# Moving the sample-row tail sum to the Pool and Scalar engines and folding the first block's second expert row into the late-row matmuls

A Trainium2 kernel in raw Bass, reviewed for correctness before it was run.

## The reference

~~~python
import jax, jax.numpy as jnp
from jax import lax
import numpy as np
D_MODEL = 1024
BATCH = 1
SEQ = 512
DEPTH = 1
DEC_BATCH = 8
DEC_SEQ = 1
PAST_LEN = 1024
PAGE_SIZE = 128
HEAD_DIM = 64
HEADS_PER_GROUP = 4
ATTN_GROUPS = ((128, 1), (512, 4), (2048, 16))
N_GROUPS = 3
N_ATTN_HEADS = HEADS_PER_GROUP * N_GROUPS
ATTN_WIDTH = N_ATTN_HEADS * HEAD_DIM
ATTN_OUT_WIDTH = HEADS_PER_GROUP * HEAD_DIM
BAND_BLOCK = 128
CONV_WIDTH = D_MODEL // 2
CONV_K = 3
N_EXPERT_GROUPS = 4
EXPERTS_PER_GROUP = 8
N_EXPERTS = N_EXPERT_GROUPS * EXPERTS_PER_GROUP
TOP_K_IN_GROUP = 2
EXPERT_FF = D_MODEL // 4
IN_COLS = 3 * ATTN_WIDTH + 3 * CONV_WIDTH + 2 * D_MODEL
RMS_EPS = 1e-6
kernel_name = 'hybrid_dilated_shortconv_hmoe_step'
def _rmsnorm(x, g):
    x32 = x.astype(jnp.float32)
    y = x32 * lax.rsqrt(jnp.mean(x32 * x32, axis=-1, keepdims=True) + RMS_EPS)
    return (y * g.astype(jnp.float32)).astype(x.dtype)
def _alibi_slopes():
    i = jnp.arange(1, N_ATTN_HEADS + 1, dtype=jnp.float32)
    return (2.0 ** (-8.0 * i / N_ATTN_HEADS)).reshape(N_GROUPS, HEADS_PER_GROUP)
def _dilated_band_attention(q, k, v, slopes, window, dilation):
    b, s, h, dh = q.shape
    n_back = window // dilation
    sub_len = s // dilation
    nblk = -(-sub_len // BAND_BLOCK)
    pad_len = nblk * BAND_BLOCK - sub_len
    def blocks(a):
        a = a.astype(jnp.float32).reshape(b, sub_len, dilation, h, dh)
        a = jnp.pad(a, ((0, 0), (0, pad_len), (0, 0), (0, 0), (0, 0)))
        return a.reshape(b, nblk, BAND_BLOCK, dilation, h, dh)
    def band(a):
        a = jnp.pad(blocks(a), ((0, 0), (1, 0), (0, 0), (0, 0), (0, 0), (0, 0)))
        return jnp.concatenate([a[:, :-1], a[:, 1:]], axis=2)
    qb, kb, vb = blocks(q), band(k), band(v)
    qi = jnp.arange(BAND_BLOCK)
    ki = jnp.arange(2 * BAND_BLOCK) - BAND_BLOCK
    delta = qi[:, None] - ki[None, :]
    key_idx = jnp.arange(nblk)[:, None] * BAND_BLOCK + ki[None, :]
    mask = ((delta >= 0) & (delta <= n_back))[None] & (key_idx >= 0)[:, None, :]
    bias = -slopes[:, None, None] * (delta * dilation).astype(jnp.float32)[None]
    sc = jnp.einsum('bnqrhd,bnkrhd->bnrhqk', qb, kb) * (dh ** -0.5) + bias[None, None, None]
    sc = jnp.where(mask[None, :, None, None], sc, -jnp.inf)
    m = jnp.max(sc, axis=-1, keepdims=True)
    e = jnp.exp(sc - m)
    den = jnp.sum(e, axis=-1, keepdims=True)
    o = jnp.einsum('bnrhqk,bnkrhd->bnqrhd', e / den, vb)
    o = o.reshape(b, nblk * BAND_BLOCK, dilation, h, dh)[:, :sub_len].reshape(b, s, h, dh)
    lse = (m + jnp.log(den))[..., 0].transpose(0, 1, 4, 2, 3)
    lse = lse.reshape(b, nblk * BAND_BLOCK, dilation, h)[:, :sub_len].reshape(b, s, h)
    return o, lse
def _dilated_cached_attention(q, k_new, v_new, kv_buf, slopes, window, dilation):
    buf_len = kv_buf.shape[1]
    t = q.shape[1]
    dh = q.shape[-1]
    offs = dilation * jnp.arange(window // dilation + 1)
    rows = buf_len + jnp.arange(t)[:, None] - offs[None, :]
    valid = rows >= 0
    rows = jnp.maximum(rows, 0)
    k_ext = jnp.concatenate([kv_buf[:, :, 0], k_new], axis=1).astype(jnp.float32)
    v_ext = jnp.concatenate([kv_buf[:, :, 1], v_new], axis=1).astype(jnp.float32)
    kg = k_ext[:, rows]
    vg = v_ext[:, rows]
    sc = (jnp.einsum('bthd,btjhd->bhtj', q.astype(jnp.float32), kg) * (dh ** -0.5)
          - slopes[:, None, None] * offs.astype(jnp.float32)[None, None, :])
    sc = jnp.where(valid[None, None], sc, -jnp.inf)
    m = jnp.max(sc, axis=-1, keepdims=True)
    e = jnp.exp(sc - m)
    den = jnp.sum(e, axis=-1, keepdims=True)
    o = jnp.einsum('bhtj,btjhd->bthd', e / den, vg)
    lse = (m + jnp.log(den))[..., 0].transpose(0, 2, 1)
    return o, lse
def _mix_groups(outs, lses, dtype):
    alpha = jax.nn.softmax(jnp.stack(lses, axis=-1), axis=-1)
    o = jnp.einsum('bthg,bthgd->bthd', alpha, jnp.stack(outs, axis=3))
    return o.reshape(o.shape[0], o.shape[1], ATTN_OUT_WIDTH).astype(dtype)
def _causal_conv(u, prefix, conv_w):
    t = u.shape[1]
    ext = jnp.concatenate([prefix, u], axis=1)
    y = sum(conv_w[j] * ext[:, j:j + t] for j in range(CONV_K))
    return y, ext[:, t:]
def _hier_moe(h, w_rg, b_rg, w_re, b_re, w_gate_e, w_up_e, w_down_e):
    bsz, t, _ = h.shape
    lg = (h @ w_rg).astype(jnp.float32) + b_rg.astype(jnp.float32)
    pg = jax.nn.softmax(lg, axis=-1)
    gidx = jnp.argmax(lg, axis=-1)
    p_top = jnp.take_along_axis(pg, gidx[..., None], axis=-1)
    le = ((h @ w_re).astype(jnp.float32) + b_re.astype(jnp.float32)).reshape(bsz, t, N_EXPERT_GROUPS, EXPERTS_PER_GROUP)
    le_sel = jnp.take_along_axis(le, gidx[..., None, None], axis=2)[..., 0, :]
    top_v, top_i = lax.top_k(le_sel, TOP_K_IN_GROUP)
    w_top = jax.nn.softmax(top_v, axis=-1) * p_top
    inner = jnp.einsum('btk,btke->bte', w_top, jax.nn.one_hot(top_i, EXPERTS_PER_GROUP, dtype=jnp.float32))
    combine = jax.nn.one_hot(gidx, N_EXPERT_GROUPS, dtype=jnp.float32)[..., :, None] * inner[..., None, :]
    combine = combine.reshape(bsz, t, N_EXPERTS).astype(h.dtype)
    a = jnp.einsum('btd,edf->btef', h, w_gate_e)
    b = jnp.einsum('btd,edf->btef', h, w_up_e)
    return jnp.einsum('btef,efd->btd', jax.nn.silu(a) * b * combine[..., None], w_down_e)
def _front(x, c, g_mix, w_ada, b_ada, w_in):
    mod = (jax.nn.silu(c) @ w_ada + b_ada)[:, None, :]
    shift1, scale1, gate1, shift2, scale2, gate2 = jnp.split(mod, 6, axis=-1)
    h = _rmsnorm(x, g_mix) * (1 + scale1) + shift1
    aw, cw = ATTN_WIDTH, CONV_WIDTH
    pts = [aw, 2 * aw, 3 * aw, 3 * aw + cw, 3 * aw + 2 * cw, 3 * aw + 3 * cw, 3 * aw + 3 * cw + D_MODEL]
    q, k, v, b_gate, c_gate, u_in, gate_a, gate_b = jnp.split(h @ w_in, pts, axis=-1)
    bsz, t = x.shape[:2]
    q, k, v = (z.reshape(bsz, t, N_GROUPS, HEADS_PER_GROUP, HEAD_DIM) for z in (q, k, v))
    return (q, k, v), c_gate * u_in, b_gate, gate_a, gate_b, (gate1, shift2, scale2, gate2)
def _back(x, mods, o_attn, o_conv, gate_a, gate_b, w_pa, w_pb, w_o, g_ffn,
          w_rg, b_rg, w_re, b_re, w_gate_e, w_up_e, w_down_e):
    gate1, shift2, scale2, gate2 = mods
    merged = jax.nn.sigmoid(gate_a) * (o_attn @ w_pa) + jax.nn.sigmoid(gate_b) * (o_conv @ w_pb)
    x = x + gate1 * (merged @ w_o)
    h = _rmsnorm(x, g_ffn) * (1 + scale2) + shift2
    return x + gate2 * _hier_moe(h, w_rg, b_rg, w_re, b_re, w_gate_e, w_up_e, w_down_e)
def _prompt_layer(x, c, lw):
    g_mix, w_ada, b_ada, w_in, conv_w, *back = lw
    (q, k, v), u, b_gate, gate_a, gate_b, mods = _front(x, c, g_mix, w_ada, b_ada, w_in)
    slopes = _alibi_slopes()
    s = x.shape[1]
    outs, lses, kv_rows = [], [], []
    for g, (window, dilation) in enumerate(ATTN_GROUPS):
        o, lse = _dilated_band_attention(q[:, :, g], k[:, :, g], v[:, :, g], slopes[g], window, dilation)
        outs.append(o)
        lses.append(lse)
        kv_rows.append(jnp.stack([k[:, :, g], v[:, :, g]], axis=2)[:, s - min(window, s):])
    o_attn = _mix_groups(outs, lses, x.dtype)
    y_conv, conv_state = _causal_conv(u, jnp.zeros_like(u[:, :CONV_K - 1]), conv_w)
    y = _back(x, mods, o_attn, b_gate * y_conv, gate_a, gate_b, *back)
    return y, (*kv_rows, conv_state)
def _sample_layer(x, c, kv_bufs, conv_buf, lw):
    g_mix, w_ada, b_ada, w_in, conv_w, *back = lw
    (q, k, v), u, b_gate, gate_a, gate_b, mods = _front(x, c, g_mix, w_ada, b_ada, w_in)
    slopes = _alibi_slopes()
    outs, lses, kv_rows = [], [], []
    for g, ((window, dilation), kv_buf) in enumerate(zip(ATTN_GROUPS, kv_bufs)):
        o, lse = _dilated_cached_attention(q[:, :, g], k[:, :, g], v[:, :, g], kv_buf, slopes[g], window, dilation)
        outs.append(o)
        lses.append(lse)
        kv_rows.append(jnp.stack([k[:, :, g], v[:, :, g]], axis=2))
    o_attn = _mix_groups(outs, lses, x.dtype)
    y_conv, conv_state = _causal_conv(u, conv_buf, conv_w)
    y = _back(x, mods, o_attn, b_gate * y_conv, gate_a, gate_b, *back)
    return y, (*kv_rows, conv_state)
def setup_inputs(seed: int = 0) -> dict:
    key = jax.random.key(seed)
    ks = jax.random.split(key, 28)
    def nrm(k, shape, scale):
        return scale * jax.random.normal(k, shape, jnp.float32)
    def kv_shape(window):
        return (DEPTH, DEC_BATCH, min(window, PAST_LEN), 2, HEADS_PER_GROUP, HEAD_DIM)
    return {
        'x_prompt': nrm(ks[0], (BATCH, SEQ, D_MODEL), 1.0),
        'x_sample': nrm(ks[1], (DEC_BATCH, DEC_SEQ, D_MODEL), 1.0),
        'cache_kv_w128': nrm(ks[2], kv_shape(ATTN_GROUPS[0][0]), 1.0),
        'cache_kv_w512': nrm(ks[3], kv_shape(ATTN_GROUPS[1][0]), 1.0),
        'cache_kv_w2048': nrm(ks[4], kv_shape(ATTN_GROUPS[2][0]), 1.0),
        'cache_conv': nrm(ks[5], (DEPTH, DEC_BATCH, CONV_K - 1, CONV_WIDTH), 1.0),
        'c_prompt': nrm(ks[6], (BATCH, D_MODEL), 1.0),
        'c_sample': nrm(ks[7], (DEC_BATCH, D_MODEL), 1.0),
        'g_mix': 1.0 + nrm(ks[8], (DEPTH, D_MODEL), 0.02),
        'w_ada': nrm(ks[9], (DEPTH, D_MODEL, 6 * D_MODEL), 0.5 * D_MODEL ** -0.5),
        'b_ada': nrm(ks[10], (DEPTH, 6 * D_MODEL), 0.02),
        'w_in': nrm(ks[11], (DEPTH, D_MODEL, IN_COLS), D_MODEL ** -0.5),
        'conv_w': nrm(ks[12], (DEPTH, CONV_K, CONV_WIDTH), CONV_K ** -0.5),
        'w_pa': nrm(ks[13], (DEPTH, ATTN_OUT_WIDTH, D_MODEL), ATTN_OUT_WIDTH ** -0.5),
        'w_pb': nrm(ks[14], (DEPTH, CONV_WIDTH, D_MODEL), CONV_WIDTH ** -0.5),
        'w_o': nrm(ks[15], (DEPTH, D_MODEL, D_MODEL), D_MODEL ** -0.5),
        'g_ffn': 1.0 + nrm(ks[16], (DEPTH, D_MODEL), 0.02),
        'w_router_group': nrm(ks[17], (DEPTH, D_MODEL, N_EXPERT_GROUPS), D_MODEL ** -0.5),
        'b_router_group': nrm(ks[18], (DEPTH, N_EXPERT_GROUPS), 0.01),
        'w_router_expert': nrm(ks[19], (DEPTH, D_MODEL, N_EXPERTS), D_MODEL ** -0.5),
        'b_router_expert': nrm(ks[20], (DEPTH, N_EXPERTS), 0.01),
        'w_gate_e': nrm(ks[21], (DEPTH, N_EXPERTS, D_MODEL, EXPERT_FF), D_MODEL ** -0.5),
        'w_up_e': nrm(ks[22], (DEPTH, N_EXPERTS, D_MODEL, EXPERT_FF), D_MODEL ** -0.5),
        'w_down_e': nrm(ks[23], (DEPTH, N_EXPERTS, EXPERT_FF, D_MODEL), EXPERT_FF ** -0.5),
        'g_final': 1.0 + nrm(ks[24], (D_MODEL,), 0.02),
    }
def reference(x_prompt, x_sample, cache_kv_w128, cache_kv_w512, cache_kv_w2048, cache_conv,
              c_prompt, c_sample, g_mix, w_ada, b_ada, w_in, conv_w, w_pa, w_pb, w_o, g_ffn,
              w_router_group, b_router_group, w_router_expert, b_router_expert,
              w_gate_e, w_up_e, w_down_e, g_final):
    xp, xs = x_prompt, x_sample
    st_p, st_s = [], []
    for l in range(DEPTH):
        lw = (g_mix[l], w_ada[l], b_ada[l], w_in[l], conv_w[l], w_pa[l], w_pb[l], w_o[l], g_ffn[l],
              w_router_group[l], b_router_group[l], w_router_expert[l], b_router_expert[l],
              w_gate_e[l], w_up_e[l], w_down_e[l])
        xp, sp = _prompt_layer(xp, c_prompt, lw)
        xs, ss = _sample_layer(xs, c_sample, (cache_kv_w128[l], cache_kv_w512[l], cache_kv_w2048[l]),
                               cache_conv[l], lw)
        st_p.append(sp)
        st_s.append(ss)
    y_prompt = _rmsnorm(xp, g_final)
    y_sample = _rmsnorm(xs, g_final)
    p_kv128, p_kv512, p_kv2048, p_conv = (jnp.stack(z) for z in zip(*st_p))
    s_kv128, s_kv512, s_kv2048, s_conv = (jnp.stack(z) for z in zip(*st_s))
    return (y_prompt, y_sample, p_kv128, p_kv512, p_kv2048, p_conv, s_kv128, s_kv512, s_kv2048, s_conv)
_drawn_inputs = setup_inputs
def setup_inputs(seed=0):
    import zlib
    import numpy as np
    out = dict(_drawn_inputs(seed))
    spreads = {}
    factors = {'cache_kv_w128': 4.087,
     'cache_kv_w512': 2.921,
     'g_ffn': 4.638,
     'b_router_group': 8.0,
     'b_router_expert': 8.0,
     'g_final': 2.814}
    for name, (base, spread) in spreads.items():
        noise = np.random.default_rng([zlib.crc32(name.encode()), seed]).standard_normal(out[name].shape)
        drawn = base * np.exp(spread * noise) if base else spread * noise
        out[name] = __import__('jax').numpy.asarray(drawn.astype(out[name].dtype))
    for name, factor in factors.items():
        out[name] = (out[name] * factor).astype(out[name].dtype)
    return out
~~~

## The kernel before

This version passed the check below.

Parts that the change does not touch are left out, as marked.

~~~python
from contextlib import ExitStack
import numpy as np
import concourse.bass as bass
from concourse import mybir
F32 = mybir.dt.float32
F32R = mybir.dt.float32r
I32 = mybir.dt.int32
U32 = mybir.dt.uint32
ALU = mybir.AluOpType
ACT = mybir.ActivationFunctionType
AX = mybir.AxisListType
P = 128
D = 1024
KD = D // P
TP = 512
TS = 8
T = TP + TS
NB = TP // P
HALF = T // 2
G, H, DH = 3, 4, 64
AW = G * H * DH
OW = H * DH
CW = D // 2
CF = CW // P
DIL = (1, 4, 16)
WIN = (128, 512, 2048)
PAST = 1024
SLOPE = (2.0 ** (-8.0 * np.arange(1, G * H + 1) / (G * H))).reshape(G, H)
NG, EG = 4, 8
NE = NG * EG
FF = D // 4
FE = FF // P
EPS = 1e-6
SCALE = DH ** -0.5
BIG = 1e30
SKIP = 4096.0
R = 64
RBITS = R.bit_length() - 1
OVER = 2 * T // (R + 1)
NTILE = NE + OVER
KEYS = tuple(min(w // d, (PAST if w > PAST else w) // d) for w, d in zip(WIN, DIL))
# ... lines 42 to 44 left out
AT = AW // P
ORDER = ([("v", V0 + f, f) for f in range(AT)] + [("k", K0 + f, f) for f in range(AT)]
# ... lines 47 to 50 left out
NQKV = 3 * AT
NCONV = NQKV + 3 * CF
NEARLY = NCONV + 3
TURNED = (2, 4, 5, 7, 2, 4, 5, 2)
WRING = 2
EUN = 4
SLOTS = 6
DSLOTS = 7
YB = 2
LATE = 2
SOON = NE - 4
SHEETS = [(h, s) for h in range(H) for s in range(4)]
PAIRS = [(4 * h + s, 4 * h + 4 + s) for h in range(0, H, 2) for s in range(4)]
NPAIR = len(PAIRS)
CHUNKS = (((0, 0, 0), (0, 1, 0), (0, 1, 1)), ((0, 2, 1), (0, 2, 2), (0, 3, 2), (0, 3, 3)),
# ... lines 66 to 79 left out
def hybrid_step(nc, x_prompt, x_sample, kv0, kv1, kv2, cache_conv, c_prompt, c_sample, g_mix, w_ada0, w_ada, b_ada, w_in,
# ... lines 81 to 83 left out
    with ctx:
        ctx.enter_context(nc.allow_non_contiguous_dma(reason="small vectors"))
        def sem(name):
            return ctx.enter_context(nc.semaphore(name))
# ... lines 88 to 93 left out
        with nc.sbuf_tensor("w_parts", [P, 2, 2, KD, P], F32R) as w_parts, \
                nc.sbuf_tensor("h_parts", [P, 2, KD, T], F32R) as h_parts:
            pass
        near = layout["X"]
        arena = ctx.enter_context(nc.sbuf_tensor("arena", [P, near], F32))
        arena_b = ctx.enter_context(nc.sbuf_tensor("arena_b", [P, at - near], F32))
# ... lines 100 to 183 left out
        own_rows = region("M", y_at, P)
        tail_in = cube(region("M", y_at + P, 3 * DH), 3)
        y64 = cube(region("QK", 3 * D, 4 * DH), 4)
        ssq64 = region("M", y_at + P + 5 * DH, 1)
        xt = cube(region("SPLIT", 16 * D, 4 * D), 4)
        yk = [cube(arena[:, wo0_at + 2 * D * i:wo0_at + 2 * D * (i + 1)], 2) for i in range(2)]
        yk += [cube(region("M", 4 * D * i, 2 * D), 2) for i in range(2)]
        y_over = [cube(region("SPLIT", 4 * D, 4 * D), 4), cube(region("X", 0, 4 * D), 4)]
        ys_over = region("X", 4 * D, D // 2)
# ... lines 193 to 226 left out
        NV = 40
# ... lines 228 to 292 left out
        ps = [ctx.enter_context(nc.psum_tensor(f"bank{i}", [P, 512], F32)) for i in range(8)]
        q_d = nc.dram_tensor("q_scratch", [TS, AW], F32).ap()
        mod_d = nc.dram_tensor("mod_scratch", [1 + TS, 6 * D], F32).ap()
        x_d = nc.dram_tensor("x_scratch", [TP, D], F32).ap()
        xs_d = nc.dram_tensor("xs_scratch", [TS, D], F32).ap()
        h_d = nc.dram_tensor("h_scratch", [2 * T, D // 2], F32).ap()
        y_d = nc.dram_tensor("y_scratch", [4 * T, D // 2], F32).ap()
        yl_d = nc.dram_tensor("y_late_scratch", [4 * T, D // 2], F32).ap()
# ... lines 301 to 364 left out
        s_smo = sem("s_smo")
        s_u = sem("s_u")
        s_cg = sem("s_cg")
        s_yb = sem("s_yb")
        s_ustw = sem("s_ustw")
        s_sig = sem("s_sig")
        s_proj = sem("s_proj")
        s_mrg = sem("s_mrg")
        s_wom = [sem(f"s_wom{i}") for i in range(2)]
        s_x2 = sem("s_x2")
        s_h2 = sem("s_h2")
        s_h2w = [sem(f"s_h2w{i}") for i in range(2)]
        s_h2T = sem("s_h2T")
        s_h2c = sem("s_h2c")
        s_rt = sem("s_rt")
        s_const = sem("s_const")
        s_mem = sem("s_mem")
        s_rank = sem("s_rank")
        s_ohs = sem("s_ohs")
        s_pick = sem("s_pick")
        s_lists = sem("s_lists")
        s_ex = sem("s_ex")
        s_ohw = sem("s_ohw")
        s_wsl = sem("s_wsl")
        s_ov = sem("s_ov")
        s_ovl = sem("s_ovl")
        s_over = sem("s_over")
        s_hg = [sem(f"s_hg{i}") for i in range(EUN)]
        s_gx = sem("s_gx")
        s_sx = sem("s_sx")
        s_t = sem("s_t")
        s_te = sem("s_te")
        s_gu = sem("s_gu")
        s_si = sem("s_si")
        s_am = sem("s_am")
        s_ta = sem("s_ta")
        s_at = sem("s_at")
        s_y = sem("s_y")
        s_ye = sem("s_ye")
        s_sc = [sem(f"s_sc{i}") for i in range(EUN)]
        s_col = sem("s_col")
        s_fct = sem("s_fct")
        s_go = sem("s_go")
        s_moe = sem("s_moe")
        s_t64 = sem("s_t64")
        s_q64 = sem("s_q64")
        s_r64 = sem("s_r64")
        s_yz = sem("s_yz")
        s_late = sem("s_late")
        s_gfin = sem("s_gfin")
        s_added = sem("s_added")
        s_xw = sem("s_xw")
        s_xl = sem("s_xl")
        s_yk = [sem(f"s_yk{i}") for i in range(5)]
        s_res = sem("s_res")
        s_out = sem("s_out")
        s_dve = sem("s_dve")
        s_pool = sem("s_pool")
        plan, batches = [], []
        halves = [(n, s) for n in range(NQKV, NEARLY) for s in range(2)]
        hc = [0]
        def more_halves(k, last=NCONV):
            while k and hc[0] < len(halves) and halves[hc[0]][0] < last:
                plan.append(("half", *halves[hc[0]]))
                hc[0] += 1
                k -= 1
        NS = len(SHEETS)
        for j in range(NPAIR):
            plan.append(("qk", j))
            more_halves(1)
        plan.append(("fold",))
        more_halves(1)
        plan.append(("spread",))
        plan += [("exp", 0), ("exp", 1), ("samples", 0)]
        more_halves(1)
        for i in range(NS):
            if i + 2 < NS:
                plan.append(("exp", i + 2))
            plan.append(("turn", i))
            batches.append(("p", i))
            more_halves(1, NCONV if i < NS - 3 else NEARLY)
            if i:
                plan.append(("pv", i - 1))
            if i in (2, 4):
                plan.append(("samples", i // 2))
            if i in (6, 7, 8):
                plan.append(("qs", i - 6))
            if i in (9, 10, 12, 13, 14):
                plan.append({9: ("exp_s",), 10: ("norm_s",), 12: ("turn_s",), 13: ("pv_s",), 14: ("join_s",)}[i])
        plan.append(("pv", NS - 1))
        plan.append(("turn_u", len(batches)))
        batches.append(("u",))
        more_halves(99, NEARLY)
        QB, PT, PV = (2, 3, 4, 5), (5, 6, 2), (3, 4)
        LATE_BANK = ((0, 1), (2, 3), (4, 7), (5, 6))
        RB = [(4 if i == 0 else i - 1) for i in range(5)]
# ... lines 461 to 480 left out
        def _(sp):
# ... lines 482 to 580 left out
            for i in range(4):
                sp.dma_start(xt[:, i], x_d[i * P:i * P + P]).then_inc(s_xl, 16)
            for j in range(EUN):
                sp.wait_ge(s_sc[j], 16 * len(range(j, NE - LATE, EUN)))
            for i in range(4):
                sp.dma_start(yk[i], y4[i * P:(i + 1) * P]).then_inc(s_yk[i], 16)
                if i == 1:
                    sp.wait_ge(s_y, NE - 4)
# ... lines 589 to 604 left out
            for q, rows_d in enumerate((y4, yl4)):
                for kk in range(2):
                    sp.dma_start(y64[:, 2 * q + kk], rows_d[TP:T, kk].rearrange("b (c d) -> b c d", c=16)
                                 ).then_inc(s_yk[4], 16)
            for i in range(3):
                sp.wait_ge(s_res, i + 1)
                sp.dma_start(yp_v[i], res[:, i]).then_inc(s_out, 16)
            sp.wait_ge(s_res, 4)
            sp.dma_start(ys_v.rearrange("b (c d) -> (b c) d", c=16), tail_in[:, 0]).then_inc(s_out, 16)
            for c in range(2):
                half = slice(512 * c, 512 * (c + 1))
# ... lines 616 to 619 left out
        def _(pool):
# ... lines 621 to 767 left out
                if isinstance(e, int):
                    return lists[:, which, e:e + 1]
                pool.tensor_copy(kept[:, j:j + 1], lists[:, which, bass.ds(e, 1)]).then_inc(s, 1)
                apart(s, e - NE + 1)
                return kept[:, j:j + 1]
            def gather(e, j):
                apart(s_t, e - EUN + 1)
                ix = index_of(e, j, 0, gi, s_gx)
                pool.indirect_dma_start(out=hg[:, j], out_offset=None, in_=h_d,
                                        in_offset=bass.IndirectOffsetOnAxis(ap=ix, axis=0),
                                        bounds_check=last_read, oob_is_err=False).then_inc(s_hg[j], 16)
            def scatter(e, j):
                ix = index_of(e, j, 1, si, s_sx)
                apart(s_ye, e + 1)
                late = not isinstance(e, int) or e >= NE - LATE
                pool.indirect_dma_start(out=yl_d if late else y_d, out_offset=bass.IndirectOffsetOnAxis(ap=ix, axis=0),
                                        in_=ys_over if late and not isinstance(e, int) else ys[:, j % YB], in_offset=None, bounds_check=last_written, oob_is_err=False
                                        ).then_inc(s_sc[j], 16)
            for e in range(EUN):
                gather(e, e)
            for e in range(NE):
                if e + EUN < NE:
                    gather(e + EUN, e % EUN)
                scatter(e, e % EUN)
                if e == 10:
                    link(pool.memset(own_rows, 1.0))
                    for base, sign in ((0, 1), (TS * 2 - 1, -1)):
                        link(pool.affine_select(out=own_rows, in_=own_rows, compare_op=ALU.is_ge, fill=0.0, base=base,
                                                pattern=[[-16 * sign, TS], [0, 16]], channel_multiplier=sign))
                    link(pool.iota(iota_t, pattern=[[1, P]], base=0, channel_multiplier=0,
                                   allow_small_or_imprecise_dtypes=True))
                    pool.engine_nop().then_inc(s_const, 1)
            pool.wait_ge(s_over, 1)
            n_over = pool.value_load(nover[0:1, 0:1], min_val=0, max_val=OVER)
            with pool.If(n_over > 0):
                for j in range(EUN):
                    pool.wait_ge(s_sc[j], 16 * (NE // EUN))
                link(pool.memset(zeros, 0.0))
                clear(yl_d, 0, 4 * TP)
                pool.wait_ge(s_yz, 64)
                with pool.Fori(0, n_over) as o:
                    apart(s_ye, o + NE)
                    gather(o + NE, 0)
                    scatter(o + NE, 0)
                    apart(s_sc[0], 16 * o + (16 * (NE // EUN) + 16))
                pool.engine_nop().then_inc(s_moe, 2)
            for n, i in enumerate((0, 1, 2, 4, 3)):
                pool.wait_ge(s_ms, 10 + n + 1)
                pool.tensor_tensor(rstd[:, i:i + 1], rstd[:, i:i + 1], minus_half, ALU.pow).then_inc(s_rstd, 1)
        logits = [ps[1][:, 448:484]] + [ps[0][:, 64 * n:64 * n + NG + NE] for n in range(1, 5)]
        ranked = [ps[0][:, 0:NE]] + [ps[1][:, NE * n:NE * n + NE] for n in range(1, 5)]
        def copy_h2(act, n):
            r = rows[RB[n]]
            for c in range(2):
                act.wait_ge(s_h2T, 2 * n + c + 1)
                if n and c == 0:
                    act.wait_ge(s_rt, n)
                act.activation(h2T[:, 4 * c:4 * c + 4, 0:r],
                               ps[6 + c][:].rearrange("p (k t) -> p k t", k=4)[:, :, 0:r], ACT.Copy).then_inc(s_h2c, 1)
        @block.scalar
        def _(act):
            act.dma_start(crow[0:1], c_prompt).then_inc(s_c, 16)
            act.dma_start(crow[1:1 + TS], c_sample).then_inc(s_c, 16)
            act.dma_start(ccrow[0:2 * TS], cache_conv[0].rearrange("b j c -> (b j) c")).then_inc(s_c, 16)
            act.dma_start(ccrow[2 * TS:2 * TS + 3], conv_w[0]).then_inc(s_c, 16)
            act.dma_start(g8, g_mix.rearrange("o (k p) -> (o k) p", p=P)).then_inc(s_c, 16)
            act.wait_ge(s_c, 16 * 5)
            act.activation(crow, crow, ACT.Silu).then_inc(s_cond, 1)
            act.wait_ge(s_bz, 1)
            b_v = b_ada[0].rearrange("(g j n) -> g j n", g=3, j=4)
            for j in range(4):
                at = 12 * (j % 2)
                act.dma_start(ada_bias[32 * j:32 * j + 1 + TS, at:at + 4].rearrange("p s n -> p (s n)"),
                              b_v[0, j:j + 1].to_broadcast([1 + TS, 512])).then_inc(s_bada, 16)
            for i in range(5):
                act.wait_ge(s_x[i], 16)
                at_least(act, s_sq, i)
                act.activation(region("VTOK", 0, D, rows[i]),
                               x[0:rows[i], i], ACT.Square, accum_out=ssq[0:rows[i], i:i + 1]).then_inc(s_sq, 1)
            def split(n):
                if n < len(ORDER):
                    act.wait_ge(s_win[n % WRING], 16 * (n // WRING + 1))
                    at_least(act, s_half, 2 * (n - 1))
                    act.activation(w_parts[:, n % 2, 0], ring[:, n % WRING], ACT.Copy).then_inc(s_whi, 1)
            def feature(n, s):
                kind, _, f = ORDER[n]
                if s == 0 and n:
                    split(n + 1)
                if kind in "ub":
                    return
                act.wait_ge(s_half, 2 * n + s + 1)
                src = tile_bank[n][s][:, 0:HALF]
                span = slice(s * HALF, (s + 1) * HALF)
                if kind in "vkq":
# ... lines 862 to 935 left out
            for n, i in enumerate(RB):
                r = rows[i]
                if n:
                    copy_h2(act, n - 1)
                for c, total in enumerate((ssq, mx)):
                    half = slice(512 * c, 512 * (c + 1))
                    act.wait_ge(s_x2, 2 * n + c + 1)
                    act.activation(h2t[0:r, n % 2, half], x[0:r, i, half], ACT.Square, scale=1.0 / 32.0,
                                   accum_out=total[0:r, i:i + 1]).then_inc(s_sq, 1)
            copy_h2(act, 4)
            act.wait_ge(s_ex, 1)
            act.activation(ex, ex, ACT.Exp).then_inc(s_qexp, 1)
            def expert(e, j, last=None):
                b = j % 2
                act.wait_ge(s_t, e + 1)
                at_least(act, s_gu, e - 1)
                act.activation(hTe[:, b], ps[b][:], ACT.Copy).then_inc(s_te, 1)
            def silu_of(e, j):
                b = j % 2
                act.wait_ge(s_gu, e + 1)
                at_least(act, s_am, e - 1)
                act.activation(silu[:, b], ps[2 + b][:, 0:P], ACT.Silu).then_inc(s_si, 1)
            expert(0, 0)
            for e in range(NE):
                if e + 1 < NE and e < SOON:
                    expert(e + 1, e + 1)
                silu_of(e, e)
                if e + 1 < NE and e >= SOON:
                    expert(e + 1, e + 1)
                if e == 12:
                    act.wait_ge(s_xw, 16 * 5)
                    gate_rows = mod_d[1:1 + TS, 5 * D:6 * D].rearrange("b (c d) -> b c d", c=16)
                    gain = g_final.rearrange("(o c d) -> o c d", o=1, c=16).to_broadcast([TS, 16, DH])
                    act.dma_start(tail_in[:, 0], xs_d.rearrange("b (c d) -> b c d", c=16)).then_inc(s_t64, 16)
                    act.dma_start(tail_in[:, 1], gate_rows).then_inc(s_t64, 16)
                    act.dma_start(tail_in[:, 2], gain).then_inc(s_t64, 16)
            act.wait_ge(s_over, 1)
            n_over = act.value_load(nover[0:1, 0:1], min_val=0, max_val=OVER)
            with act.If(n_over > 0):
                with act.Fori(0, n_over) as o:
                    expert(o + NE, 0)
                    silu_of(o + NE, 0)
                act.wait_ge(s_moe, 1)
            for i in range(3):
                act.wait_ge(s_x2, 10 + i + 1)
                act.activation(res[:, i], xt[:, i], ACT.Square, scale=1.0 / 32.0, accum_out=ssq[:, i:i + 1]).then_inc(s_sq, 1)
            for c, total in enumerate((ssq, mx)):
                half = slice(512 * c, 512 * (c + 1))
                act.wait_ge(s_x2, 14 + c)
                act.activation(res[:, 3, half], xt[:, 3, half], ACT.Square, scale=1.0 / 32.0,
                               accum_out=total[:, 3:4]).then_inc(s_sq, 1)
        @block.vector
        def _(dve):
            own = [0]
            def link(ins):
                own[0] += 1
                ins.then_inc(s_dve, 1)
                dve.wait_ge(s_dve, own[0])
            dve.memset(ada_bias.rearrange("p c n -> p (c n)"), 0.0).then_inc(s_bz, 1)
            link(dve.memset(cvec.rearrange("p k r -> p (k r)"), 0.0))
            dve.wait_ge(s_bias, 2)
            link(dve.tensor_scalar(apart4, delta_i, DIL[2] // DIL[1] - 1, None, ALU.bitwise_and))
            dve.scalar_tensor_tensor(out=nb2, in0=apart4, scalar=-BIG, in1=nb1, op0=ALU.mult, op1=ALU.add
                                     ).then_inc(s_bias, 1)
            dve.wait_ge(s_ident, 1)
            quarter = ident.rearrange("p (j k r) -> p j k r", j=2, k=2)
            dve.tensor_tensor(both_quarters.rearrange("p (j r) -> p j r", j=2), quarter[:, :, 0], quarter[:, :, 1], ALU.add)
            dve.wait_ge(s_cond, 2)
            dve.tensor_copy(cvec[:, :, 0:1 + TS], cube(ps[2][:, 0:KD * 32], KD)[:, :, 0:1 + TS])
            dve.tensor_copy(ccT, cube(ps[3][:, 0:CF * 32], CF)[:, :, 0:19])
            dve.tensor_copy(gmixT, ps[3][:, CF * 32:CF * 32 + KD]).then_inc(s_cond, 1)
            for i in range(5):
                r = rows[i]
                dve.wait_ge(s_sq, i + 1)
                dve.tensor_scalar(rstd[0:r, i:i + 1], ssq[0:r, i:i + 1], 1.0 / D, EPS, ALU.mult, ALU.add).then_inc(s_ms, 1)
                dve.wait_ge(s_rstd, i + 1)
                dve.tensor_scalar(x[0:r, i], x[0:r, i], rstd[0:r, i:i + 1], None, ALU.mult).then_inc(s_xn, 1)
            def split(n):
                if n < len(ORDER):
                    dve.wait_ge(s_whi, n + 1)
                    dve.tensor_tensor(w_parts[:, n % 2, 1], ring[:, n % WRING], w_parts[:, n % 2, 0], ALU.subtract
                                      ).then_inc(s_wlo, 1)
            def ada_out(g):
                dve.wait_ge(s_bada, 128)
                dve.wait_ge(s_adamm, 4 * g + 8)
                dve.tensor_tensor(mods[:, 4 * g:4 * g + 4], cube(ps[6 + g % 2][:], 4), ada_bias[:, 4 * g:4 * g + 4],
                                  ALU.add).then_inc(s_adaev, 1)
            def first_out(j):
                if j == 0:
                    dve.wait_ge(s_bada, 64)
                dve.wait_ge(s_adamm, 4 * j + 4)
                dve.tensor_tensor(mods[:, 0:4], cube(ps[6][:], 4), ada_bias[:, 12 * j:12 * j + 4], ALU.add
                                  ).then_inc(s_adaev, 1)
# ... lines 1029 to 1374 left out
                    extra_places()
                elif e == 2:
                    extra_rows()
                elif e == 7:
                    extra_lists()
                elif e == 14:
                    late_tokens()
            def late_tokens():
                dve.wait_ge(s_const, 2)
                link(dve.tensor_scalar(tok_i, lists[:, 1, NE - LATE:NE], 2, None, ALU.arith_shift_right))
                link(dve.tensor_copy(tok_f, tok_i))
                for n in range(LATE):
                    for b in range(NB):
                        dve.tensor_scalar(token_of[:, n, b * P:(b + 1) * P], iota_t, float(b * P), tok_f[:, n:n + 1],
                                          ALU.add, ALU.is_equal)
            for e in range(NE):
                act_of(e, e)
                if e == 0:
                    dve.wait_ge(s_wsl, 1)
                    link(dve.tensor_copy(per_slot[:, 2, 0:NE], ps[5][:, 0:NE]))
                elif e <= SOON:
                    down_of(e - 1, (e - 1) % EUN, 16 * ((e - 1) // EUN))
                act_turned(e, e)
                factor_of(e, e, column(e))
                overflow(e)
                if SOON <= e < NE - 1:
                    down_of(e, e % EUN, 16 * (e // EUN))
            n_over = dve.value_load(nover[0:1, 0:1], min_val=0, max_val=OVER)
            down_of(NE - 1, (NE - 1) % EUN, 16 * ((NE - 1) // EUN))
            with dve.If(n_over > 0):
                dve.wait_ge(s_sc[2], 16 * (NE // EUN))
                with dve.Fori(0, n_over) as o:
                    act_of(o + NE, 0)
                    act_turned(o + NE, 0)
                    factor_of(o + NE, 0, column(o + NE))
                    down_of(o + NE, 0, 16 * o + 16 * (NE // EUN))
                dve.wait_ge(s_xl, 16 * 6)
                for k in range(2):
                    dve.tensor_tensor(xt, xt, y_over[k], ALU.add).then_inc(s_added, 1)
                    dve.wait_ge(s_added, k + 1)
            def first(i):
                if i == 0:
                    dve.wait_ge(s_xl, 16 * 4)
                dve.wait_ge(s_yk[i], 16)
                link(dve.tensor_tensor(xt[:, i], xt[:, i], yk[i][:, 0], ALU.add))
            def second(i):
                if i == 0:
                    link(dve.tensor_tensor(xt[:, 0], xt[:, 0], yk[0][:, 1], ALU.add))
                dve.wait_ge(s_late, i + 1)
                for c in range(2):
                    half = slice(512 * c, 512 * (c + 1))
                    ins = dve.tensor_tensor(xt[:, i, half], xt[:, i, half], ps[LATE_BANK[i][c]][:], ALU.add)
                    if c or i == 3:
                        ins.then_inc(s_x2, 1)
            def mean_square(n, i):
                dve.wait_ge(s_sq, 15 + i + 1)
                dve.tensor_scalar(rstd[:, i:i + 1], ssq[:, i:i + 1], EPS, None, ALU.add).then_inc(s_ms, 1)
            def normed(n, i, c=slice(0, D)):
                dve.wait_ge(s_rstd, 10 + n + 1)
                dve.scalar_tensor_tensor(out=res[:, i, c], in0=xt[:, i, c], scalar=rstd[:, i:i + 1], in1=gfin_b[:, c],
                                         op0=ALU.mult, op1=ALU.mult).then_inc(s_res, 1)
            def samples_summed():
                dve.wait_ge(s_t64, 48)
                dve.wait_ge(s_yk[4], 64)
                link(dve.tensor_tensor(y64[:, 0:2], y64[:, 0:2], y64[:, 2:4], ALU.add))
                link(dve.tensor_tensor(y64[:, 0], y64[:, 0], y64[:, 1], ALU.add))
                link(dve.tensor_tensor(y64[:, 0], y64[:, 0], tail_in[:, 1], ALU.mult))
                link(dve.tensor_tensor(tail_in[:, 0], tail_in[:, 0], y64[:, 0], ALU.add))
                dve.tensor_tensor_reduce(y64[:, 1], tail_in[:, 0], tail_in[:, 0], 1.0, 0.0, ALU.mult, ALU.add,
                                         ssq64).then_inc(s_q64, 1)
            def samples_mean_square():
                dve.wait_ge(s_r64, 1)
                dve.tensor_scalar(rstd[:, 4:5], ps[4][:, 0:1], 1.0 / D, EPS, ALU.mult, ALU.add).then_inc(s_ms, 1)
            def samples_normed():
                dve.wait_ge(s_rstd, 10 + 4)
                dve.scalar_tensor_tensor(out=tail_in[:, 0], in0=tail_in[:, 0], scalar=rstd[:, 4:5], in1=tail_in[:, 2],
                                         op0=ALU.mult, op1=ALU.mult).then_inc(s_res, 1)
            first(0)
            second(0)
            first(1)
            mean_square(0, 0)
            second(1)
            dve.wait_ge(s_gfin, 16)
            normed(0, 0)
            first(2)
            mean_square(1, 1)
            second(2)
            normed(1, 1)
            samples_summed()
            first(3)
            mean_square(2, 2)
            samples_mean_square()
            second(3)
            normed(2, 2)
            samples_normed()
            dve.wait_ge(s_sq, 20)
            dve.tensor_scalar(rstd[:, 3:4], ssq[:, 3:4], mx[:, 3:4], EPS, ALU.add, ALU.add).then_inc(s_ms, 1)
            for c in range(2):
                normed(4, 3, slice(512 * c, 512 * (c + 1)))
        @block.tensor
        def _(pe):
            pe.wait_ge(s_ident, 1)
            pe.wait_ge(s_cond, 1)
            idn = ident
            for k in range(KD):
                pe.transpose(ps[2][:, 32 * k:32 * k + 1 + TS], crow[:, k * P:(k + 1) * P], idn[0:1 + TS, 0:1 + TS])
            for f in range(CF):
                pe.transpose(ps[3][:, 32 * f:32 * f + 19], ccrow[:, f * P:(f + 1) * P], idn[0:19, 0:19])
            pe.transpose(ps[3][:, 32 * CF:32 * CF + KD], g8, idn[0:KD, 0:KD]).then_inc(s_cond, 1)
            pe.wait_ge(s_cond, 3)
            def ada_step(a):
                pe.wait_ge(s_ada[3], 32 * (a - 3) + 16)
                g, first = a // 4, 2 * (a % 4)
                if a == 4:
                    pe.wait_ge(s_feat, 4)
                elif a == 8:
                    pe.wait_ge(s_tok, 1)
                for k in (first, first + 1):
                    for j in range(4):
                        ins = pe.matmul(ps[6 + g % 2][32 * j:32 * j + 32, :], cvec[:, k],
                                        ada[:, k - first, 512 * j:512 * j + 512],
                                        start=(k == 0), stop=(k == KD - 1), skip_group_check=True)
                ins.then_inc(s_adamm, 1)
            def first_step(half, s):
                if half and s == 3:
                    pe.wait_ge(s_adb, 16)
                else:
                    pe.wait_ge(s_ada[s], 16 + 16 * half)
                if half and s == 0:
                    pe.wait_ge(s_adaev, 1)
                for kk in range(2):
                    for jj in range(2):
                        q = 32 * (2 * jj + kk)
                        ins = pe.matmul(ps[6][q:q + 32, :], cvec[:, 2 * s + kk], ada0[half][s][:, kk, jj],
                                        start=(s == 0), stop=(s == 3), skip_group_check=True)
# ... lines 1510 to 1607 left out
            for what, *a in plan:
# ... lines 1609 to 1696 left out
                elif what == "join_s":
                    pe.wait_ge(s_self, 2)
                    for c in range(2):
                        pe.matmul(ps[7][:, c * TS:(c + 1) * TS], selfs[:, c * P:(c + 1) * P], idn[0:TS, 0:TS],
                                  start=(c == 0), stop=False, skip_group_check=True)
                    for h in range(H):
                        c, p0 = h // 2, DH * (h % 2)
                        ins = pe.matmul(ps[7][p0:p0 + DH, c * TS:(c + 1) * TS], o_own, idn[:, 32 * h:32 * h + TS],
                                        start=False, stop=True, skip_group_check=True)
                    ins.then_inc(s_join, 1)
            pe.wait_ge(s_wp, 32)
# ... lines 1708 to 1743 left out
            def ranks(n):
                pe.wait_ge(s_mem, max(n + 1, 2))
                pe.matmul(ranked[n], ones, past[:, n], start=True, stop=False, skip_group_check=True)
                pe.matmul(ranked[n], upper, member[:, RB[n]], start=False, stop=True, skip_group_check=True).then_inc(s_rank, 1)
            def pick(n):
                i = RB[n]
# ... lines 1750 to 1871 left out
                    gate_up(e, e, e % SLOTS, 32 * (e // SLOTS + 1))
                if e + 1 < NE and e >= SOON:
                    turn_rows(e + 1, e + 1, 16 * ((e + 1) // EUN + 1))
                if e == 0:
                    weigh()
                elif e <= SOON:
                    finish(e - 1)
                turn_act(e, e)
                if SOON <= e < NE - 1:
                    finish(e)
                if e == 7:
                    pe.wait_ge(s_ov, 1)
                    for n, i in enumerate(RB):
                        r = rows[i]
                        for k in range(2):
                            ins = pe.matmul(ps[7][:, 128:128 + 3 * OVER], ov_slot[0:r, i, k],
                                            ov_val[0:r, i, k].rearrange("p v o -> p (v o)"),
                                            start=(n == 0 and k == 0), stop=(n == 4 and k == 1), skip_group_check=True)
                    ins.then_inc(s_ovl, 1)
            pe.wait_ge(s_over, 1)
            used0, down0 = len(range(0, NE, SLOTS)), len(range(0, NE, DSLOTS))
            n_over = pe.value_load(nover[0:1, 0:1], min_val=0, max_val=OVER)
            finish(NE - 1)
            with pe.If(n_over > 0):
                with pe.Fori(0, n_over) as o:
                    turn_rows(o + NE, 0, 16 * o + (16 * (NE // EUN) + 16))
                    gate_up(o + NE, 0, 0, 32 * o + (32 * used0 + 32))
                    turn_act(o + NE, 0)
                    down(o + NE, 0, 0, 16 * o + (16 * down0 + 16))
                pe.wait_ge(s_moe, 1)
            def late_rows(n, i, first):
                e = NE - LATE + n
                pe.wait_ge(s_ye, e + 1)
                for c in range(2):
                    slots = slice(R * c, R * c + R)
                    ins = pe.matmul(ps[LATE_BANK[i][c]][:], token_of[slots, n, i * P:(i + 1) * P], ys[slots, e % YB],
                                    start=first, stop=True, skip_group_check=True)
                return ins
            def second_rows(i):
                pe.wait_ge(s_yk[i], 16)
                for c in range(2):
                    ins = pe.matmul(ps[LATE_BANK[i][c]][:], idn, yk[i][:, 1, 512 * c:512 * c + 512], start=False,
                                    stop=True, skip_group_check=True)
                return ins
            for i in range(3):
                late_rows(0, i, True)
            late_rows(1, 0, False).then_inc(s_late, 1)
            late_rows(1, 1, False)
            second_rows(1).then_inc(s_late, 1)
            late_rows(0, 3, True)
            late_rows(1, 2, False)
            second_rows(2).then_inc(s_late, 1)
            late_rows(1, 3, False)
            second_rows(3).then_inc(s_late, 1)
            pe.wait_ge(s_const, 2)
            pe.wait_ge(s_q64, 1)
            pe.matmul(ps[4][:, 0:1], own_rows, ssq64, start=True, stop=True).then_inc(s_r64, 1)
_OUTS = [(1, TP, D), (TS, 1, D), (1, 1, 128, 2, H, DH), (1, 1, 512, 2, H, DH), (1, 1, 512, 2, H, DH),
         (1, 1, 2, CW), (1, TS, 1, 2, H, DH), (1, TS, 1, 2, H, DH), (1, TS, 1, 2, H, DH), (1, TS, 2, CW)]
def laid_out(t):
    def cached(a, s):
        a = a[0].reshape(TS, -1, s, 2, OW)
        return a.transpose(2, 3, 1, 0, 4).reshape(s, 2, -1, TS * OW)
    def by_rows(a):
        return a.reshape(-1, P, a.shape[-1]).transpose(1, 0, 2).reshape(P, -1)
    w_in = t["w_in"][0].reshape(KD, P, -1, P).transpose(2, 1, 0, 3).reshape(-1, P, D)
    turn = [g * EG + i for i in range(EG) for g in range(NG)]
    gate_up = np.stack([t["w_gate_e"][0], t["w_up_e"][0]], 2).reshape(NE, 2, P, 8 * FF)
    out = {name: t[name] for name in ("x_prompt", "x_sample")}
    for name, s in zip(("cache_kv_w128", "cache_kv_w512", "cache_kv_w2048"), DIL):
        out[name] = cached(t[name], s)
    out |= {name: t[name] for name in ("cache_conv", "c_prompt", "c_sample", "g_mix")}
    first = t["w_ada"][0][:, 0:2 * D].reshape(4, 2, P, 2, 2, 512)
    out["w_ada0"] = first.transpose(4, 0, 2, 1, 3, 5).reshape(2, 4, P, 2 * D)
    out["w_ada"] = t["w_ada"][:, :, 2 * D:]
    out["b_ada"] = t["b_ada"]
    out["w_in"] = w_in[[n for _, n, _ in ORDER]]
    out["conv_w"] = t["conv_w"]
    out["w_pa"], out["w_pb"] = by_rows(t["w_pa"][0]), by_rows(t["w_pb"][0])
    out["w_o"] = np.stack([by_rows(t["w_o"][0][:, 512 * c:512 * c + 512]) for c in range(2)])
    out["g_ffn"] = t["g_ffn"]
    out["w_router"] = by_rows(np.concatenate([t["w_router_expert"][0][:, turn], t["w_router_group"][0]], 1))
    out["b_router"] = np.concatenate([t["b_router_expert"][:, turn], t["b_router_group"]], 1)
    out["w_gate_up"] = gate_up[turn]
    out["w_down"] = t["w_down_e"][0].reshape(NE, FE, P, D).transpose(0, 2, 1, 3).reshape(NE, P, FE * D)[turn]
    out["g_final"] = t["g_final"]
    return out
def kernel(**inputs):
    import concourse.bacc as bacc
    from concourse.bass_utils import run_bass_kernel_spmd
    nc = bacc.Bacc("TRN2", target_bir_lowering=False, num_devices=1)
    arrays, args = {}, []
    for name, a in laid_out({name: np.asarray(a) for name, a in inputs.items()}).items():
        a = np.ascontiguousarray(a)
        arrays[f"in_{name}"] = a
        args.append(nc.dram_tensor(f"in_{name}", a.shape, mybir.dt.from_np(a.dtype), kind="ExternalInput").ap())
    for i, shape in enumerate(_OUTS):
        args.append(nc.dram_tensor(f"out_{i}", shape, F32, kind="ExternalOutput").ap())
# ... lines 1970 to 1973 left out
~~~

## The change

The change takes work off the Vector engine at the end of the kernel. The four small sums that build the sample rows run on Pool, and their sum of squares runs on Scalar through `accum_out`, handed over by a new semaphore `s_sum64`. Block 0's second expert row is now added in PSUM by an identity matmul, as blocks 1 to 3 already did. The late-row matmuls are reordered so that the first two blocks finish early.

~~~diff
--- before.py
+++ after.py
@@ -407,8 +407,9 @@
         s_go = sem("s_go")
         s_moe = sem("s_moe")
         s_t64 = sem("s_t64")
         s_q64 = sem("s_q64")
+        s_sum64 = sem("s_sum64")
         s_r64 = sem("s_r64")
         s_yz = sem("s_yz")
         s_late = sem("s_late")
         s_gfin = sem("s_gfin")
@@ -810,9 +811,18 @@
                     gather(o + NE, 0)
                     scatter(o + NE, 0)
                     apart(s_sc[0], 16 * o + (16 * (NE // EUN) + 16))
                 pool.engine_nop().then_inc(s_moe, 2)
+            def samples_summed():
+                pool.wait_ge(s_t64, 48)
+                pool.wait_ge(s_yk[4], 64)
+                link(pool.tensor_tensor(y64[:, 0:2], y64[:, 0:2], y64[:, 2:4], ALU.add))
+                link(pool.tensor_tensor(y64[:, 0], y64[:, 0], y64[:, 1], ALU.add))
+                link(pool.tensor_tensor(y64[:, 0], y64[:, 0], tail_in[:, 1], ALU.mult))
+                pool.tensor_tensor(tail_in[:, 0], tail_in[:, 0], y64[:, 0], ALU.add).then_inc(s_sum64, 1)
             for n, i in enumerate((0, 1, 2, 4, 3)):
+                if n == 2:
+                    samples_summed()
                 pool.wait_ge(s_ms, 10 + n + 1)
                 pool.tensor_tensor(rstd[:, i:i + 1], rstd[:, i:i + 1], minus_half, ALU.pow).then_inc(s_rstd, 1)
         logits = [ps[1][:, 448:484]] + [ps[0][:, 64 * n:64 * n + NG + NE] for n in range(1, 5)]
         ranked = [ps[0][:, 0:NE]] + [ps[1][:, NE * n:NE * n + NE] for n in range(1, 5)]
@@ -978,8 +988,11 @@
                 act.wait_ge(s_moe, 1)
             for i in range(3):
                 act.wait_ge(s_x2, 10 + i + 1)
                 act.activation(res[:, i], xt[:, i], ACT.Square, scale=1.0 / 32.0, accum_out=ssq[:, i:i + 1]).then_inc(s_sq, 1)
+                if i == 2:
+                    act.wait_ge(s_sum64, 1)
+                    act.activation(y64[:, 1], tail_in[:, 0], ACT.Square, accum_out=ssq64).then_inc(s_q64, 1)
             for c, total in enumerate((ssq, mx)):
                 half = slice(512 * c, 512 * (c + 1))
                 act.wait_ge(s_x2, 14 + c)
                 act.activation(res[:, 3, half], xt[:, 3, half], ACT.Square, scale=1.0 / 32.0,
@@ -1417,10 +1430,8 @@
                     dve.wait_ge(s_xl, 16 * 4)
                 dve.wait_ge(s_yk[i], 16)
                 link(dve.tensor_tensor(xt[:, i], xt[:, i], yk[i][:, 0], ALU.add))
             def second(i):
-                if i == 0:
-                    link(dve.tensor_tensor(xt[:, 0], xt[:, 0], yk[0][:, 1], ALU.add))
                 dve.wait_ge(s_late, i + 1)
                 for c in range(2):
                     half = slice(512 * c, 512 * (c + 1))
                     ins = dve.tensor_tensor(xt[:, i, half], xt[:, i, half], ps[LATE_BANK[i][c]][:], ALU.add)
@@ -1432,17 +1443,8 @@
             def normed(n, i, c=slice(0, D)):
                 dve.wait_ge(s_rstd, 10 + n + 1)
                 dve.scalar_tensor_tensor(out=res[:, i, c], in0=xt[:, i, c], scalar=rstd[:, i:i + 1], in1=gfin_b[:, c],
                                          op0=ALU.mult, op1=ALU.mult).then_inc(s_res, 1)
-            def samples_summed():
-                dve.wait_ge(s_t64, 48)
-                dve.wait_ge(s_yk[4], 64)
-                link(dve.tensor_tensor(y64[:, 0:2], y64[:, 0:2], y64[:, 2:4], ALU.add))
-                link(dve.tensor_tensor(y64[:, 0], y64[:, 0], y64[:, 1], ALU.add))
-                link(dve.tensor_tensor(y64[:, 0], y64[:, 0], tail_in[:, 1], ALU.mult))
-                link(dve.tensor_tensor(tail_in[:, 0], tail_in[:, 0], y64[:, 0], ALU.add))
-                dve.tensor_tensor_reduce(y64[:, 1], tail_in[:, 0], tail_in[:, 0], 1.0, 0.0, ALU.mult, ALU.add,
-                                         ssq64).then_inc(s_q64, 1)
             def samples_mean_square():
                 dve.wait_ge(s_r64, 1)
                 dve.tensor_scalar(rstd[:, 4:5], ps[4][:, 0:1], 1.0 / D, EPS, ALU.mult, ALU.add).then_inc(s_ms, 1)
             def samples_normed():
@@ -1459,9 +1461,8 @@
             first(2)
             mean_square(1, 1)
             second(2)
             normed(1, 1)
-            samples_summed()
             first(3)
             mean_square(2, 2)
             samples_mean_square()
             second(3)
@@ -1914,13 +1915,14 @@
                                     stop=True, skip_group_check=True)
                 return ins
             for i in range(3):
                 late_rows(0, i, True)
-            late_rows(1, 0, False).then_inc(s_late, 1)
-            late_rows(1, 1, False)
-            second_rows(1).then_inc(s_late, 1)
+            for i in range(2):
+                late_rows(1, i, False)
+            for i in range(2):
+                second_rows(i).then_inc(s_late, 1)
+            late_rows(1, 2, False)
             late_rows(0, 3, True)
-            late_rows(1, 2, False)
             second_rows(2).then_inc(s_late, 1)
             late_rows(1, 3, False)
             second_rows(3).then_inc(s_late, 1)
             pe.wait_ge(s_const, 2)
~~~

## The check

The check is the build for the chip, then a run in the instruction-level simulator with its race detector on. The run must end, and the outputs must be finite and agree with the reference within bounds. The ways it can end:

A. it passes
B. a data race: two accesses to the same memory (SBUF, PSUM or DRAM) that nothing orders, a PSUM bank conflict among them
C. a semaphore race: a wait that different increments can meet, or an increment or clear that is not ordered with a wait and can change what the wait sees
D. deadlock or hang: instructions wait on each other for ever, whether the build finds the cycle, the simulator stops, or the run times out
E. NaN or inf turns up in an output or on the way
F. wrong values: finite, but they differ from the reference by more than the check allows
G. a read of memory that was never written or still holds another tile's data, or an access out of bounds
H. the build refuses the kernel: no space, an operand or instruction that the hardware rules do not allow, or a check of the builder such as low-precision accumulation
I. the chip stops the program with an error

## The review, before the run

**Least trusted: Pool's `link` after the conditional.** The new `samples_summed` makes three `link(pool.tensor_tensor(...))` calls after the `with pool.If(n_over > 0):` block. Pool's `link` is in the omitted lines. The Vector version does `own[0] += 1`, increments `s_dve`, and waits for `own[0]`. If Pool's is the same over `s_pool`, the count is a build-time Python number.

Inside the If stands `link(pool.memset(zeros, 0.0))`. It raises `own[0]` when the code is traced, but raises `s_pool` only when the branch runs. Let N be the links before the If. The first link in `samples_summed` is number N+2 and waits for `s_pool >= N+2`. With the branch skipped, only N+1 increments ever occur, so Pool waits for ever.

Before the change no Pool link followed the If, so the mismatch was harmless. Vector code avoids the same trap: its conditional adds use a separate `s_added`, not `link`. The If does not balance counts either.

**Is the branch taken?** There are 520 tokens with two experts each, so 1040 assignments over 32 experts, about 32.5 per expert against R = 64. `g_ffn` times 4.638 scales the token-dependent logits to a spread near 4.8. The router biases are about 0.08, and the shift shared by the prompt tokens adds about 0.3. Loads stay near balanced, with a maximum around 50. So `n_over` should be 0 and the branch skipped.

**What would follow.** `s_sum64` stays 0, and Scalar stops at `act.wait_ge(s_sum64, 1)` after `s_sq` 18. PE stops at `s_q64`, Vector at `s_r64` and SP at the third `s_res`.

**Other waits.** Without that wait there is no cycle. The `y64` loads are issued before SP's `s_res` waits, and `s_t64` reaches 48 from Scalar's three early DMAs. Pool's pow trips still match `s_ms` 11 to 15 in the order 0, 1, 2, 4, 3. `s_sq` still runs 16 to 20, because the new activation increments only `s_q64`.

**PSUM bank 4.** Block 2 uses banks 4 and 7, and the `own_rows` matmul overwrites `ps[4][:, 0:1]`. Its wait on `s_q64` used to follow Vector's `second(2)` in program order. Now Scalar posts `s_q64` after waiting for `s_x2` 13, which `second(2)` posts. Still ordered.

**`tail_in` and `y64`.** Pool's last write is passed on through `s_sum64`. Scalar reads `tail_in[:, 0]` and writes `y64[:, 1]`, whose Pool read was linked earlier. Vector's in-place write in `samples_normed` follows `s_q64`, then `s_r64`. The DMA-loaded `tail_in[:, 2]` reaches Vector through the same chain.

**Late rows.** `late_rows(0, i, True)` opens banks 0 to 4 and 7, and all later `late_rows` and `second_rows` matmuls on them use `start=False`. `s_late` reaches 1 after block 0's second row and 2 after block 1's. It then reaches 3 and 4, matching `dve.wait_ge(s_late, i + 1)`. `second_rows(0)` waits for `s_yk[0]`. Banks 5 and 6 open after `late_rows(1, ...)` has waited for `s_ye` at NE, as before.

**Numerics and operands.** The sum of squares is unscaled, which matches the `1.0 / D` in `samples_mean_square`. The identity add is the one blocks 1 to 3 already use. All Pool operands are SBUF float32, so the Trainium skill's rule (PSUM — Partial Sum Buffer) that GpSimd cannot reach PSUM is kept. `ssq64` is written by `accum_out` before PE reads it.

The remaining doubt is the hidden body of Pool's `link`, and whether the inputs overflow an expert.

Chances: A 11%, B 4%, C 2%, D 78%, E 1%, F 2%, G 1%, H 1%, I 0%.

Forecast: D.

## The result

The version deadlocked.

~~~text
DeadlockException: Deadlock detected!
simulate(): machine quiescent with 29 timeline(s) still parked — deadlock:
  core 0 I-1698: parked on DeviceAcquire { device: Engine { engine: Activation, component: WAIT_STAGE }, role: OTHER, parts: DeviceParts { mask: 65535, mode: 0 } }
  core 0 I-1698: parked on SemWait { wait: SyncWait { sync_type: semaphore, id: 238, ant_name: Some("s_sum64"), wait_mode: sem_ge_imm, wait_value: Some(1), wait_reg: None }, receive_overhead_ns: 8 }
  core 0 I-1700: parked on DeviceAcquire { device: Engine { engine: Activation, component: WAIT_STAGE }, role: OTHER, parts: DeviceParts { mask: 65535, mode: 0 } }
  core 0 I-1702: parked on DeviceAcquire { device: Engine { engine: Activation, component: WAIT_STAGE }, role: OTHER, parts: DeviceParts { mask: 65535, mode: 0 } }
  core 0 I-3101: parked on SemWait { wait: SyncWait { sync_type: semaphore, id: 239, ant_name: Some("s_r64"), wait_mode: sem_ge_imm, wait_value: Some(1), wait_reg: None }, receive_overhead_ns: 7 }
  core 0 I-3103: parked on DeviceAcquire { device: Engine { engine: DVE, component: WAIT_STAGE }, role: OTHER, parts: DeviceParts { mask: 65535, mode: 0 } }
  core 0 I-3104: parked on DeviceAcquire { device: Engine { engine: DVE, component: WAIT_STAGE }, role: OTHER, parts: DeviceParts { mask: 65535, mode: 0 } }
  core 0 I-3106: parked on DeviceAcquire { device: Engine { engine: DVE, component: WAIT_STAGE }, role: OTHER, parts: DeviceParts { mask: 65535, mode: 0 } }
  core 0 I-3108: parked on DeviceAcquire { device: Engine { engine: DVE, component: WAIT_STAGE }, role: OTHER, parts: DeviceParts { mask: 65535, mode: 0 } }
  core 0 I-3110: parked on DeviceAcquire { device: Engine { engine: DVE, component: WAIT_STAGE }, role: OTHER, parts: DeviceParts { mask: 65535, mode: 0 } }
  core 0 I-3112: parked on DeviceAcquire { device: Engine { engine: DVE, component: WAIT_STAGE }, role: OTHER, parts: DeviceParts { mask: 65535, mode: 0 } }
  core 0 I-3114: parked on DeviceAcquire { device: Engine { engine: DVE, component: WAIT_STAGE }, role: OTHER, parts: DeviceParts { mask: 65535, mode: 0 } }
  core 0 I-469: parked on SemWait { wait: SyncWait { sync_type: semaphore, id: 251, ant_name: Some("s_res"), wait_mode: sem_ge_imm, wait_value: Some(3), wait_reg: None }, receive_overhead_ns: 0 }
  core 0 I-7883: parked on DeviceAcquire { device: Engine { engine: PE, component: WAIT_STAGE }, role: OTHER, parts: DeviceParts { mask: 65535, mode: 0 } }
[cut]
~~~

## The repair

A later version passed the same check. Against the failing version:

~~~diff
--- before.py
+++ after.py
@@ -809,21 +809,24 @@
                 with pool.Fori(0, n_over) as o:
                     apart(s_ye, o + NE)
                     gather(o + NE, 0)
                     scatter(o + NE, 0)
                     apart(s_sc[0], 16 * o + (16 * (NE // EUN) + 16))
                 pool.engine_nop().then_inc(s_moe, 2)
             def samples_summed():
                 pool.wait_ge(s_t64, 48)
                 pool.wait_ge(s_yk[4], 64)
-                link(pool.tensor_tensor(y64[:, 0:2], y64[:, 0:2], y64[:, 2:4], ALU.add))
-                link(pool.tensor_tensor(y64[:, 0], y64[:, 0], y64[:, 1], ALU.add))
-                link(pool.tensor_tensor(y64[:, 0], y64[:, 0], tail_in[:, 1], ALU.mult))
+                pool.tensor_tensor(y64[:, 0:2], y64[:, 0:2], y64[:, 2:4], ALU.add).then_inc(s_sum64, 1)
+                pool.wait_ge(s_sum64, 1)
+                pool.tensor_tensor(y64[:, 0], y64[:, 0], y64[:, 1], ALU.add).then_inc(s_sum64, 1)
+                pool.wait_ge(s_sum64, 2)
+                pool.tensor_tensor(y64[:, 0], y64[:, 0], tail_in[:, 1], ALU.mult).then_inc(s_sum64, 1)
+                pool.wait_ge(s_sum64, 3)
                 pool.tensor_tensor(tail_in[:, 0], tail_in[:, 0], y64[:, 0], ALU.add).then_inc(s_sum64, 1)
             for n, i in enumerate((0, 1, 2, 4, 3)):
                 if n == 2:
                     samples_summed()
                 pool.wait_ge(s_ms, 10 + n + 1)
                 pool.tensor_tensor(rstd[:, i:i + 1], rstd[:, i:i + 1], minus_half, ALU.pow).then_inc(s_rstd, 1)
         logits = [ps[1][:, 448:484]] + [ps[0][:, 64 * n:64 * n + NG + NE] for n in range(1, 5)]
         ranked = [ps[0][:, 0:NE]] + [ps[1][:, NE * n:NE * n + NE] for n in range(1, 5)]
         def copy_h2(act, n):
@@ -984,19 +987,19 @@
             with act.If(n_over > 0):
                 with act.Fori(0, n_over) as o:
                     expert(o + NE, 0)
                     silu_of(o + NE, 0)
                 act.wait_ge(s_moe, 1)
             for i in range(3):
                 act.wait_ge(s_x2, 10 + i + 1)
                 act.activation(res[:, i], xt[:, i], ACT.Square, scale=1.0 / 32.0, accum_out=ssq[:, i:i + 1]).then_inc(s_sq, 1)
                 if i == 2:
-                    act.wait_ge(s_sum64, 1)
+                    act.wait_ge(s_sum64, 4)
                     act.activation(y64[:, 1], tail_in[:, 0], ACT.Square, accum_out=ssq64).then_inc(s_q64, 1)
             for c, total in enumerate((ssq, mx)):
                 half = slice(512 * c, 512 * (c + 1))
                 act.wait_ge(s_x2, 14 + c)
                 act.activation(res[:, 3, half], xt[:, 3, half], ACT.Square, scale=1.0 / 32.0,
                                accum_out=total[:, 3:4]).then_inc(s_sq, 1)
         @block.vector
         def _(dve):
             own = [0]
~~~

## Which parts matter

Each of these was run through the same check:

- only the part of the repair at lines 818 to 820 (from `link(pool.tensor_tensor(y64[:, 0:2], y64[:, 0:2], y64[:, 2:4], ALU.add`) of the failing version: failed with a data race ("RaceCondition: Single-core race (core 0) / WRITE(arena_b) without proper synchronization with prior op READ(arena_b) which is Pool instruction #201, but this WRITE is only synchronized with Pool instructions through #200. / Prior Instruction I-937 :  PL TensorTensor wait:S[s_sum64]>=1 out=[dt.float32@arena_b_set+16896:[[24048, 128], [1, 64]]] in=[dt.float32@arena_b_set+16896:[[24048, 128], [1, 64]], dt.float32@arena_b_set+16960:[[24048, 128], [1, 64]]] op=AluOpType.add  update:S[s_sum64]++1")
- only the part of the repair at lines 993 to 993 (from `act.wait_ge(s_sum64, 1)`) of the failing version: deadlocked, as before

## Why

**Where the engines stop.** The message puts Activation at `s_sum64` with `wait_value: Some(1)`, the wait for `s_r64` at 1 in the Vector stream, and the wait for `s_res` at 3 in the SP stream.

In code order the chain runs as follows.
- On SP, the store of `res[:, 2]` comes after `sp.wait_ge(s_res, 3)`. The third increment is Vector's `normed(2, 2)`.
- On Vector, `normed(2, 2)` comes after `samples_mean_square()`, whose first line is `dve.wait_ge(s_r64, 1)`.
- On PE, the `own_rows` matmul that posts `s_r64` comes after `pe.wait_ge(s_q64, 1)`.
- On Scalar, the activation that posts `s_q64` comes after `act.wait_ge(s_sum64, 1)`.
- On Pool, the only post of `s_sum64` is the last `tensor_tensor` of `samples_summed()`, after three `link(...)` calls.

So everything hangs from Pool, which never reaches that last instruction.

**Why Pool stops.** Pool's `link` is in lines left out. The Vector one adds 1 to the Python counter `own[0]`, increments a semaphore by 1, and waits for `own[0]`. If Pool's does the same, the count is fixed when the code is traced.

Before `samples_summed()` in Pool's code stands `with pool.If(n_over > 0):`, containing `link(pool.memset(zeros, 0.0))`. Tracing counts that link always, while the semaphore gets its increment only if the branch runs.

With N links before the If and the branch skipped, the first link after it raises the semaphore to N+1. It waits for N+2 or more, the excess being the number of links traced inside the branch. `clear` may add some; its body is left out. No later increment precedes that wait on Pool, so it cannot end.

The version before had no Pool link after this If in the lines shown, so the miscount never mattered.

**What the repair removes.** The first part replaces the three links. Each of the first three operations now increments `s_sum64`, followed by a wait for 1, 2 and 3; the last operation posts 4. All of this is straight-line code on a semaphore incremented nowhere else in the lines shown, so traced count and real count agree whether or not the branch runs.

With this part alone the run failed instead with a data race. The prior instruction it prints is a Pool `TensorTensor` that waits for `s_sum64` at 1 and is itself Pool instruction #201. Its operands match the second sum, which reads `y64[:, 1]`. Scalar's wait for 1 is now met by the first sum (#200), so its activation may write `y64[:, 1]` too early. The writer is not named in the text, but this activation fits.

The second part, `act.wait_ge(s_sum64, 4)`, restores the order. Alone it still deadlocked, as it must: the links remain and `s_sum64` could reach only 1.

So the first part cures the deadlock, and the second is owed to the new meaning of the count. Together they fix the program rather than quiet the check. The reordered PE late rows, the dropped Vector add for block 0 and the move to Pool and Scalar are untouched in the passing version, so none of them is by itself the cause; the move to Pool matters only through the links it put after the If.

**What is not settled.** Pool's own entry does not appear in the cut message, and no run prints `n_over` or the link semaphore's value. The waits on `s_t64` and `s_yk[4]` are cleared as suspects: they stay in the repaired version, which passes. That the mismatch comes from the skipped branch is inferred from the code.

## On a chip

Yes, it would hang on the chip whenever the branch is skipped, since Pool would wait for a semaphore value that no instruction can produce. The Trainium skill (Debugging Trainium Hangs) lists unsatisfiable semaphore waits as a cause of kernel hangs. The count itself rests on the code, with Pool's `link` read as the Vector one; it was not run on a chip.

## The review in hindsight

The review was right, in both letter and place. The step that decided it was to follow the helper's build-time count through the conditional: "It raises `own[0]` when the code is traced, but raises `s_pool` only when the branch runs." It then noticed that "Before the change no Pool link followed the If", which explains why the older version passed. The chain it predicted through `s_sum64`, `s_r64` and the third `s_res` is what the message shows.

It also marked its two assumptions, the hidden body of Pool's `link` and the branch being skipped.

One number is firmer than the visible code allows. "The first link in `samples_summed` is number N+2" holds only if `clear(yl_d, 0, 4 * TP)`, also inside the If, makes no links of its own. The conclusion does not depend on it, since any excess of one or more hangs.

## What to carry to other kernels

When a helper counts its waits in a Python variable at build time, check every call that sits inside a runtime conditional or loop. A call of the helper added after such a block waits for increments that a skipped branch never makes, even if every call before the block works. Give work after the block its own semaphore with literal counts. When a semaphore gains increments, check the waits on it in other engines as well: the half-repair here turned the deadlock into a data race.
